# A change to a kernel

A Trainium2 kernel in raw Bass. Each change is traced through the code before it is run; then its result is given, and at the end why.

## The inputs

From the reference program:

~~~python
D_MODEL = 1024
BATCH = 1
SEQ = 512
DEPTH = 2
GRID_W = 64
CTX_LEN = 256
EPS = 1e-6
LN_EPS = 64e-5
MIX_W = D_MODEL
CHUNK = 128
A_GROUPS = 4
A_WIDTH = MIX_W // 2
A_GDIM = A_WIDTH // A_GROUPS
B_HEAD = 64
B_WIDTH = MIX_W // 2
B_HEADS = B_WIDTH // B_HEAD
DECAY_LORA = 64
AAA_LORA = 64
GATE_LORA = 128
C_WIDTH = MIX_W
C_HEADS = 4
C_HEAD = C_WIDTH // C_HEADS
QKV_BLOCK = 4
C_CHUNK = 128
D_FF = 2816
N_EVEN = (DEPTH + 1) // 2
N_ODD = DEPTH // 2
AB_IN = 2 * A_WIDTH + 3 * B_WIDTH + 2 * DECAY_LORA + 2 * AAA_LORA + GATE_LORA
C_IN = 2 * C_WIDTH + 4 * C_HEADS
_first_inputs = first_inputs
_narrow_inputs = first_inputs
DN_HEADS = 4
DN_DK = 128
DN_DV = 128
DN_QK = DN_HEADS * DN_DK
DN_V = DN_HEADS * DN_DV
DN_CONV = 5
CHUNK_2 = 64
N_DIR = 2
CF_WIDTH = 512
CF_CONV = 31
N_BRANCH = 2
D_IN = sum(SIZES)
_drawn_inputs = setup_inputs
def setup_inputs(seed=0):
    out = dict(first_inputs(seed))
    for name, value in second_inputs(seed + 1).items():
        if name != "x":
            out[name + "_2"] = value
    return out
def setup_inputs(seed=0):
    import zlib
    import numpy as np
    out = dict(_drawn_inputs(seed))
    spreads = {}
    factors = {'dn_norm_w_2': 3.445,
     'cf_conv_b_2': 8.0,
     'cf_ln_w_2': 5.789,
     'cf_ln_b_2': 8.0,
     'gate_b_2': 8.0}
    for name, (base, spread) in spreads.items():
        noise = np.random.default_rng([zlib.crc32(name.encode()), seed]).standard_normal(out[name].shape)
        drawn = base * np.exp(spread * noise) if base else spread * noise
        out[name] = __import__('jax').numpy.asarray(drawn.astype(out[name].dtype))
    for name, factor in factors.items():
        out[name] = (out[name] * factor).astype(out[name].dtype)
    return out
~~~

## The kernel

This version passes the check below. Parts that the changes do not touch are left out, as marked.

~~~python
from contextlib import ExitStack, contextmanager
import math
import concourse.bass as bass
from concourse import mybir
F32 = mybir.dt.float32
F32R = mybir.dt.float32r
U32 = mybir.dt.uint32
ALU = mybir.AluOpType
ACT = mybir.ActivationFunctionType
AX = mybir.AxisListType.X
P = 128
D = 1024
KD = D // P
CTX, LAT = 256, 512
# ... lines 15 to 19 left out
RC = 64
RDECAY = math.exp(-0.5)
MC = 128
# ... lines 23 to 39 left out
    before = [s < t, s > t]
# ... lines 41 to 82 left out
        self.sem = sem
# ... lines 84 to 86 left out
        if who.turn is None or self not in who.per:
# ... lines 88 to 97 left out
    def wait_ge(self, sig, n=1):
        self.e.wait_ge(sig.sem, sig.due(self, n))
# ... lines 100 to 117 left out
def build(nc, A, out, ctx):
    SIGNALS.clear()
    V, S, G, M = nc.vector, nc.scalar, nc.gpsimd, nc.tensor
# ... lines 121 to 127 left out
    def parts_at(name, n, before=0):
# ... lines 129 to 153 left out
    wh_ab = [parts_at(f"w_high_ab{i}", D, 8 * J4 + D * i if i < 3 else 3 * J4)[:, :] for i in range(SLOTS)]
    HH_FFN, WH_FFN = 21808, 28720
    hh_ffn = tiles8(parts_at("h_high_ffn", A8, HH_FFN))
    wh_ffn = [parts_at(f"w_high_ffn{i}", D, WH_FFN + D * i)[:, :] for i in range(SLOTS)]
    hh_m = tiles8(parts_at("h_high_m", A8, 2 * A8 + 2 * L8))
    wh_m = [parts_at(f"w_high_m{i}", D, 2 * A8 + L8 + D * i)[:, :] for i in range(SLOTS)]
# ... lines 160 to 163 left out
    wh_c = [h_low[:, D * i:D * i + D] for i in range(SLOTS)]
    mix_high = tiles8(parts_at("mix_high", A8, 3 * J4))
    mix_low = [parts_at(f"mix_low{i}", J4, at)[:, :].rearrange("p (k t) -> p k t", k=4) for i, at in enumerate((0, 9 * J4))]
    wh_a = [parts_at(f"w_high_a{i}", D, 6 * J4 + D * i if i < 3 else 8 * J4)[:, :] for i in range(SLOTS)]
# ... lines 168 to 172 left out
    wh_d = [parts_at(f"w_high_d{i}", D, at)[:, :] for i, at in enumerate((24 * LAT, 26 * LAT, 31480, 31480 + D))]
    wh_b = [parts_at(f"w_high_b{i}", D, 16 * LAT + D * i)[:, :] for i in range(SLOTS)]
# ... lines 175 to 181 left out
    arena = sb("arena", ARENA)
# ... lines 183 to 202 left out
    phase_done = signal("phase_done")
    sq_ready = signal("squares_ready")
    sum_ready = signal("sums_ready")
    ms_ready = signal("mean_squares_ready")
    root_ready = signal("roots_ready")
    scaled = signal("scaled_ready")
    moved = signal("inputs_moved")
    dve_step = signal("dve_step")
# ... lines 211 to 215 left out
    made = signal("dve_made")
# ... lines 217 to 220 left out
    to_dve = signal("act_to_dve")
# ... lines 222 to 225 left out
    def link(e, step, ins):
        ins.then_inc(step.sem, 1)
        e.wait_ge(step)
# ... lines 229 to 380 left out
    def rms_act(act, src, scratch, n, segs, rt, added=False, between=None):
        lo, hi = segs[0][0], segs[-1][0] + segs[-1][1]
        for k in range(n):
            if added:
                act.wait_ge(to_act)
            S.activation(scratch(k)[:, lo:hi], src(k)[:, lo:hi], ACT.Square).then_inc(sq_ready.sem, 1)
        if between:
            between()
        act.wait_ge(ms_ready)
        S.activation(rt[:, lo:hi], rt[:, lo:hi], ACT.Sqrt).then_inc(root_ready.sem, 1)
    def rms_pe(pe, scratch, n, segs, matrix=ones):
        for k in range(n):
            pe.wait_ge(sq_ready)
# ... lines 394 to 397 left out
    def rms_dve(dve, segs, rt, scale, eps=EPS):
        dve.wait_ge(sum_ready)
        for seg in segs:
            ins = V.tensor_scalar(rt[:, seg[0]:seg[0] + seg[1]], psum[4 + (seg[0] == 0)][:, 0:seg[1]], scale, eps,
                                  ALU.mult, ALU.add)
        ins.then_inc(ms_ready.sem, 1)
        dve.wait_ge(root_ready)
# ... lines 405 to 420 left out
    def norm_spread_pe(pe, segs):
        lo, hi = extent(segs)
        pe.wait_ge(cols_ready)
        for c in range(lo // P, hi // P):
            ins = M.matmul(RT[:, P * c:P * c + P], norm_cols[:, c:c + 1].to_broadcast([P, P]), ident, start=True, stop=True)
        ins.then_inc(rt_spread.sem, 1)
    def y_sums_pe(pe, sq, segs):
        pe.wait_ge(y_summed)
        token_sums_pe(pe, 0, 2, sq(0), segs)
        pe.wait_ge(y_squared, KD)
        token_sums_pe(pe, 1, 2, sq(KD - 1), segs)
# ... lines 432 to 449 left out
    def norm_root_act(act, segs):
        lo, hi = extent(segs)
        S.activation(spare, ones[:, 0:1], ACT.Sqrt)
        act.wait_ge(ms_ready)
        t = norm_cols[:, lo // P:hi // P]
        S.activation(t, t, ACT.Sqrt).then_inc(root_ready.sem, 1)
    def x_square_act(act, k, segs):
        lo, hi = extent(segs)
        act.wait_ge(to_act)
        S.activation(hT[:, k, lo:hi], xT[:, k, lo:hi], ACT.Square).then_inc(x_squared.sem, 1)
# ... lines 460 to 470 left out
    def norm_roots_dve(dve, segs, n):
# ... lines 472 to 476 left out
        if n > 1:
            link(dve, dve_step, V.tensor_reduce(t, sums.rearrange("p (c k) -> p c k", k=n), AX, ALU.add))
            sums = t
        V.tensor_scalar(t, sums, 1.0 / D, EPS, ALU.mult, ALU.add).then_inc(ms_ready.sem, 1)
        dve.wait_ge(root_ready)
# ... lines 482 to 493 left out
    def prenorm_split_dve(dve, segs, high):
# ... lines 495 to 497 left out
        for at, n in reversed(segs):
            tokens = slice(at, at + n)
            for k in range(KD + 1):
                if k < KD:
                    V.tensor_tensor(hT[:, k, tokens], xT[:, k, tokens], RT[:, tokens], ALU.mult).then_inc(scaled.sem, 1)
                if k:
                    dve.wait_ge(to_dve)
                    V.tensor_tensor(hlT[:, k - 1, tokens], hT[:, k - 1, tokens], high[:, k - 1, tokens].bitcast(F32),
                                    ALU.subtract).then_inc(h_ready.sem, 1)
    def prenorm_split_act(act, segs, which, high):
        for seg in reversed(segs):
            at = slice(seg[0], seg[0] + seg[1])
            for k in range(KD):
                act.wait_ge(scaled)
                for out in (high, hT):
                    ins = S.activation(out[:, k, at], hT[:, k, at], ACT.Identity, bias=mod_col(which + 1, k, seg),
                                       scale=mod_col(which, k, seg))
                ins.then_inc(to_dve.sem, 1)
# ... lines 516 to 525 left out
    def prenorm_dve(dve, segs, rt, weight=None):
        rms_dve(dve, segs, rt, 1.0 / D)
# ... lines 528 to 534 left out
    def prenorm_act(act, segs, which):
        for k in range(KD):
            act.wait_ge(scaled)
            for seg in segs:
                t = hT[:, k, seg[0]:seg[0] + seg[1]]
                ins = S.activation(t, t, ACT.Identity, bias=mod_col(which + 1, k, seg), scale=mod_col(which, k, seg))
            ins.then_inc(to_dve.sem, 1)
    ADA_GROUPS, ADA_FIRST, ADA_EARLY = 2 * 6 * D // 512, 2 * D // 512, 6
# ... lines 543 to 594 left out
    def ada_dve(dve, bank, lo, hi):
        dve.wait_ge(ada_done)
        link(dve, dve_step, V.tensor_tensor(mods[:, 2 * lo:2 * hi].rearrange("p (n s) -> p n s", s=2),
                                            bank[:, 2 * lo:2 * hi].rearrange("p (n s) -> p n s", s=2),
                                            cols("ada_b", lo, hi - lo).unsqueeze(2).to_broadcast([P, hi - lo, 2]),
                                            ALU.add))
    def modv_first_dve():
        mod = mods[:, 0:96].rearrange("p (i k s) -> p i k s", i=6, s=2)
        mv = modv[:, :].rearrange("p (i k s) -> p i k s", i=6, s=2)
        V.scalar_tensor_tensor(mv[:, 0], mod[:, 1], 1.0, cols("mix_pre", 0, 8).unsqueeze(2).to_broadcast([P, 8, 2]),
                               ALU.add, ALU.mult)
        return V.tensor_copy(mv[:, 1], mod[:, 0])
    def modv_dve(dve, layer):
        mod = mods[:, 96 * layer:96 * layer + 96].rearrange("p (i k s) -> p i k s", i=6, s=2)
        mv = modv[:, :].rearrange("p (i k s) -> p i k s", i=6, s=2)
        for a, pre, post in ((0, "mix_pre", "mix_post"), (3, "ffn_pre", "ffn_post")):
            wpre = cols(pre, 8 * layer, 8).unsqueeze(2).to_broadcast([P, 8, 2])
            wpost = cols(post, 8 * layer, 8).unsqueeze(2).to_broadcast([P, 8, 2])
# ... lines 613 to 621 left out
    GT = [GT0, take4(room)]
# ... lines 623 to 719 left out
    def mixer_ab_in_act(act):
# ... lines 721 to 743 left out
        act.wait_ge(ms_ready)
        S.activation(vstat[:, 0:24], vstat[:, 0:24], ACT.Sqrt).then_inc(root_ready.sem, 1)
# ... lines 746 to 751 left out
        for i in range(12):
# ... lines 753 to 762 left out
            if 0 <= j < 4:
                if j >= 2:
                    act.wait_ge(kk_summed)
                S.activation(bprod[j % 2], kT[:, j, :], ACT.Square, scale=cols("b_kk", j)).then_inc(kk_squared.sem, 1)
# ... lines 767 to 769 left out
        act.wait_ge(ms_ready)
        S.activation(kk_cols, kk_cols, ACT.Sqrt).then_inc(root_ready.sem, 1)
    def mixer_ab_in_dve(dve):
# ... lines 773 to 796 left out
        V.tensor_scalar(kk_cols, KK_SUMS, 1e-12, None, ALU.max).then_inc(ms_ready.sem, 1)
        dve.wait_ge(root_ready)
# ... lines 799 to 805 left out
    def spatial_dve(dve):
# ... lines 807 to 810 left out
        link(dve, dve_step, V.tensor_reduce(vstat[:, 0:24], groups(vsq), AX, ALU.add))
        V.tensor_scalar(vstat[:, 0:24], vstat[:, 0:24], 1.0 / P, EPS, ALU.mult, ALU.add).then_inc(ms_ready.sem, 1)
        dve.wait_ge(root_ready)
        link(dve, dve_step, V.reciprocal(vstat[:, 0:24], vstat[:, 0:24]))
        V.tensor_tensor(groups(vtok), groups(vtok), vstat[:, 0:24].unsqueeze(2).to_broadcast([P, 24, P]),
                        ALU.mult).then_inc(values_ready.sem, 1)
        for g in range(4):
            dve.wait_ge(prod)
            for bank, seg in ((psum[6], BOTH[0]), (psum[4], BOTH[1])):
                n = seg[1] // P
                ins = V.scalar_tensor_tensor(vz[:, seg[0]:seg[0] + seg[1]].rearrange("p (n t) -> p n t", n=n),
                                             bank[:, 0:seg[1]].rearrange("p (n t) -> p n t", n=n), cols("a_gv", g),
                                             bs_rep[:, P * g:P * g + P].unsqueeze(1).to_broadcast([P, n, P]),
# ... lines 824 to 833 left out
    def lora_pe(pe):
        def spread_kk(j):
# ... lines 836 to 839 left out
            for c in range(6):
                for h in range(2):
                    at = 12 * j + 2 * c + h
                    ins = M.matmul(KK_RT[HALF[h], P * c:P * c + P], kk_cols[:, at:at + 1].to_broadcast([P, 64]), ident,
# ... lines 844 to 932 left out
    X = scan_take(512).rearrange("p (j h t) -> p j h t", j=4, h=2)
# ... lines 934 to 1123 left out
    def rwkv_act(act):
        def exps(i):
            for d in range(2):
# ... lines 1127 to 1129 left out
                S.activation(EM[d][:, :, 1 - d:65 - d], g, ACT.Exp, scale=-RDECAY)
                S.activation(PM[:, d], g, ACT.Exp, scale=RDECAY).then_inc(exps_ready.sem, 1)
# ... lines 1132 to 1168 left out
    def rwkv_dve(dve):
# ... lines 1170 to 1182 left out
        def update(s, lv):
            V.copy_predicated(X[:, 2 * s:2 * s + 2].rearrange("p j h t -> p h j t"),
                              level_mask[lv].unsqueeze(1).unsqueeze(1).to_broadcast([P, 2, 2, RC]),
                              pair(s, P, P).rearrange("p h (j t) -> p h j t", j=2)).then_inc(x_ready.sem, 1)
        def couplings(s):
            V.tensor_tensor(NT[:, :, 2 * s:2 * s + 2, :], pair(s, 0, P).rearrange("p h (j t) -> p h j t", j=2),
                            both_mask.unsqueeze(1).unsqueeze(1).to_broadcast([P, 2, 2, RC]), ALU.mult)\
                .then_inc(nt_ready.sem, 1)
        def keep_scores_b(i):
            dve.wait_ge(scores_done)
            V.tensor_tensor(SC0[i % 2], SCORES[0].rearrange("p (d j t) -> p d j t", d=2, j=4),
                            incl_mask.unsqueeze(2).to_broadcast([P, 2, 4, RC]), ALU.mult).then_inc(scores_read.sem, 1)
        def keep_scores_k(i, d):
            dve.wait_ge(scores_done)
            V.tensor_tensor(SC1[i % 2][d], SCORES[1 + d].rearrange("p (j a t) -> p j a t", j=4, a=2),
                            order_mask[d].unsqueeze(1).to_broadcast([P, 4, 2, RC]), ALU.mult)\
                .then_inc(scores_read.sem, 1)
        def take_state(i, d):
# ... lines 1201 to 1203 left out
            V.tensor_tensor(ST[d], ST[d], PCOL[i % 3][d].unsqueeze(2).to_broadcast([P, 4, RC]), ALU.mult)
# ... lines 1205 to 1211 left out
        def last_update(i, s):
            dve.wait_ge(dx_done)
            V.copy_predicated(XT[i % 2][:, 2 * s:2 * s + 2].rearrange("p j d t -> p j (d t)"),
                              last_mask.unsqueeze(1).to_broadcast([P, 2, P]),
# ... lines 1216 to 1261 left out
    def rwkv_pool(pool):
        for i in range(NCH):
            for s in range(2):
                if i:
                    pool.wait_ge(p_done, 1 if s else 9)
                G.tensor_copy(X[:, 2 * s:2 * s + 2].rearrange("p j h t -> p (j h) t"),
                              ident64.unsqueeze(1).to_broadcast([P, 4, RC])).then_inc(x_filled.sem, 1)
    def rwkv_out_pe(pe):
        pe.wait_ge(made)
# ... lines 1271 to 1285 left out
    def rwkv_out_act(act):
# ... lines 1287 to 1293 left out
        act.wait_ge(ms_ready)
        S.activation(ystat[:, 48:96], ystat[:, 48:96], ACT.Sqrt).then_inc(root_ready.sem, 1)
        for i in range(2):
            split_high_act(act, first + i, wh_a)
        for j in range(4):
            act.wait_ge(prod_act)
            for seg in BOTH:
                ins = S.activation(GT[1][:, j, seg[0]:seg[0] + seg[1]], bank_of(act.tiles % 2, seg), ACT.Identity,
                                   bias=cols("b_ln_b", j), scale=cols("b_ln_g", j))
# ... lines 1303 to 1328 left out
    def rwkv_out_dve(dve):
        y = yacc.rearrange("p n j v -> p (n j) v")
        sq = flat(GT[0]).rearrange("p (m v) -> p m v", v=RC)
        link(dve, dve_step, V.tensor_reduce(ystat[:, 0:48], y, AX, ALU.add))
        link(dve, dve_step, V.tensor_scalar(ystat[:, 0:48], ystat[:, 0:48], 1.0 / RC, None, ALU.mult))
        spread = lambda a: ystat[:, a:a + 48].unsqueeze(2).to_broadcast([P, 48, RC])
        link(dve, dve_step, V.tensor_tensor(y, y, spread(0), ALU.subtract))
        link(dve, dve_step, V.tensor_tensor(sq, y, y, ALU.mult))
        link(dve, dve_step, V.tensor_reduce(ystat[:, 48:96], sq, AX, ALU.add))
        V.tensor_scalar(ystat[:, 48:96], ystat[:, 48:96], 1.0 / RC, LN_EPS, ALU.mult, ALU.add).then_inc(ms_ready.sem, 1)
        dve.wait_ge(root_ready)
        link(dve, dve_step, V.reciprocal(ystat[:, 48:96], ystat[:, 48:96]))
        V.tensor_tensor(y, y, spread(48), ALU.mult).then_inc(made.sem, 1)
# ... lines 1342 to 1368 left out
    def keep_squared(dst, sq, segs, which):
        def evict(i, p):
            for seg in segs:
                ins = S.activation(sq(i)[:, seg[0]:seg[0] + seg[1]], bank_of(p, seg), ACT.Square)
            ins.then_inc(y_squared.sem, 1)
            for seg in segs:
                ins = S.activation(dst(i)[:, seg[0]:seg[0] + seg[1]], bank_of(p, seg), ACT.Identity,
                                   scale=mod_col(which, i, seg))
# ... lines 1377 to 1619 left out
    def latent_up_act(act, first):
        act.wait_ge(grid_clear)
        for t in range(KF):
# ... lines 1623 to 1629 left out
            S.activation(grid_room(q), a, ACT.Identity, scale=cols("ffn_conv", KF * 13 + t)).then_inc(a_read.sem, 1)
# ... lines 1631 to 1678 left out
    NL = LAT // MC
# ... lines 1680 to 1682 left out
    VONE = 257
    vflat = mroom.take(NC6 * 4 * VONE)
    vtk = vflat.rearrange("p (c h v) -> p c h v", c=NC6, h=4)
    hacc = mroom.take(NL * D).rearrange("p (c f) -> p c f", c=NL)
# ... lines 1687 to 1698 left out
    mstat = mroom.take(16)
    mrt = mroom.take(T)
    bdm = [mroom.take(3 * P) for _ in range(2)]
    rows = Room(0, NL * D, flat(hacc))
# ... lines 1703 to 1742 left out
        for seg in segs:
            a, b = seg[0], seg[0] + seg[1]
            ins = V.scalar_tensor_tensor(dst[:, a + 1:b], src[:, a:b - 1], w(0), dst[:, a + 1:b], ALU.mult, ALU.add)
        link(dve, step, ins)
        for seg in segs:
            a, b = seg[0], seg[0] + seg[1]
            ins = V.scalar_tensor_tensor(dst[:, a:b - 1], src[:, a + 1:b], w(2), dst[:, a:b - 1], ALU.mult, ALU.add)
        return ins
    def mlstm_in_dve(dve):
        for k in range(KD):
            dve.wait_ge(tile_read)
            shift3_dve(dve, xmT[:, k, :], xcT[:, k, :], lambda tap: cols("c_conv", 8 * tap + k), BOTH, dve_step)\
                .then_inc(to_act.sem, 1)
        tile_read.skip(dve, 9)
    def mlstm_mid_pe(pe):
        for n in range(KD):
            pe.wait_ge(made)
            w = bdm[n % 2]
            for src, m in ((xmT, 2), (xcT, 1)):
                pe.wait_ge(tile_read)
                for c in range(NC6):
                    p = pe.tiles % 2
                    dst = psum[2 * p + 1][:, P * c:P * c + P] if c < 2 else psum[2 * p][:, P * (c - 2):P * (c - 1)]
                    ins = M.matmul(dst, src[:, n, P * c:P * c + P], w[:, P * m:P * m + P], start=True, stop=True)
                ins.then_inc(prod_act.sem, 1)
                pe.tiles += 1
            pe.wait_ge(tile_read)
            p = pe.tiles % 2
            for m in range(2):
                ins = M.matmul(psum[2 * p + m][:, :], w[:, P * m:P * m + P], xcT[:, n, CTX:T], start=True, stop=True)
            ins.then_inc(prod_act.sem, 1)
            pe.tiles += 1
        pe.wait_ge(made)
        pe.wait_ge(made_act)
        for c in range(NC6):
            for i, r in enumerate((RA, RW, RX, RK)):
                dst = psum[6][:, 32 * c + 8 * i:32 * c + 8 * i + 8].rearrange("p (d h) -> p d h", d=2)
                M.matmul(dst, r[0:64, P * c:P * c + P], ident[0:64, 0:64].rearrange("p (d r) -> p d r", d=2)[:, :, 0:4],
                         start=True, stop=True)
        for u in range(8):
            row = 32 * (u // 4) + u % 4
            ins = M.matmul(psum[7][:, 6 * u:6 * u + 6], ident[0:64, row:row + 1].to_broadcast([64, P]),
                           mrow[0:64, 12:18], start=True, stop=True)
        ins.then_inc(prod.sem, 1)
    def mlstm_mid_act(act):
        r = slice(0, 64)
        act.wait_ge(to_act)
        link(act, act_step, S.activation(RW[r, :], RX[r, :], ACT.Abs))
        S.activation(RW[r, :], RW[r, :], ACT.Exp, scale=-1.0).then_inc(to_dve.sem, 1)
        act.wait_ge(to_act)
        S.activation(RW[r, :], RW[r, :], ACT.Ln).then_inc(to_dve.sem, 1)
        for n in range(KD):
            for what, scale in (("v", 1.0), ("k", C_SCALE)):
                act.wait_ge(prod_act)
                p, at = act.tiles % 2, slice(P * (n % 2), P * (n % 2) + P)
                dst = vtk[:, :, n // 2, at] if what == "v" else ktk[:, :, P * n:P * n + P]
                S.activation(dst[:, 0:2], psum[2 * p + 1][:, 0:256].rearrange("p (c f) -> p c f", c=2),
                             ACT.Identity, scale=scale)
                S.activation(dst[:, 2:6], psum[2 * p][:, :].rearrange("p (c f) -> p c f", c=4),
                             ACT.Identity, scale=scale).then_inc(tile_read.sem, 1)
                act.tiles += 1
            act.wait_ge(prod_act)
            p = act.tiles % 2
            S.activation(qstage(n), psum[2 * p][:, :], ACT.Identity)
            S.activation(kqT[:, n, :], psum[2 * p + 1][:, :], ACT.Identity, scale=C_SCALE).then_inc(tile_read.sem, 1)
            act.tiles += 1
        act.wait_ge(to_act)
        S.activation(RW[r, :], RW[r, :], ACT.Exp, scale=-1.0)
        S.activation(RX[r, :], RX[r, :], ACT.Exp, scale=-1.0)
        S.activation(mrow[r, 12:18], mrow[r, 12:18], ACT.Exp, scale=-1.0)
        S.activation(RK[r, :], RK[r, :], ACT.Exp).then_inc(made_act.sem, 1)
    C_SCALE = 1.0 / 16.0
    def qstage(n):
        return xmT[:, n, CTX:T]
    def mlstm_mid_dve(dve):
        r = slice(0, 64)
        loaded(dve, 9)
        V.tensor_copy(RX[r, :], RX[64:128, :]).then_inc(to_act.sem, 1)
        V.memset(mrow[r, 0:24], 0.0)
        V.memset(RM[r, :], 1.0)
# ... lines 1823 to 1828 stand in the diff
                ins = V.tensor_tensor(bdm[n % 2][:, P * a:P * a + P].rearrange("p (g o) -> p g o", o=4),
                                      bdw[:, a, n, :].unsqueeze(1).to_broadcast([P, 32, 4]),
                                      diag4.rearrange("p (g o) -> p g o", o=4), ALU.mult)
            ins.then_inc(made.sem, 1)
        weights(0)
        weights(1)
        dve.wait_ge(to_dve)
        V.tensor_scalar(RW[r, :], RW[r, :], 1.0, None, ALU.add).then_inc(to_act.sem, 1)
        dve.wait_ge(to_dve)
        link(dve, dve_step, V.scalar_tensor_tensor(RB[r, :], RX[r, :], 0.0, RW[r, :], ALU.min, ALU.subtract))
        for c in range(NC6):
            for d, q in enumerate((slice(0, 32), slice(32, 64))):
                s = RB[q, P * c:P * c + P]
                o = RM[q, 0:P]
                if d:
                    s = s[:, ::-1]
                ins = V.tensor_tensor_scan(s, o, s, 0.0, ALU.mult, ALU.add)
        link(dve, dve_step, ins)
        link(dve, dve_step, V.tensor_tensor(RA[r, :], RA[r, :], RB[r, :], ALU.subtract))
        for i in range(NC6):
            for d, q in enumerate((slice(0, 32), slice(32, 64))):
                c = mchunk(d, i)
                src, dst = RA[q, P * c:P * c + P], RK[q, P * c:P * c + P]
                if d:
                    src, dst = src[:, ::-1], dst[:, ::-1]
                end = P * c + (0 if d else P - 1)
                link(dve, dve_step, V.tensor_tensor_scan(dst, RM[q, 0:P], src, mrow[q, c:c + 1], ALU.mult, ALU.max))
                link(dve, dve_step, V.tensor_copy(mrow[q, 6 + c:7 + c], RK[q, end:end + 1]))
                if i < NC6 - 1:
                    nx = mchunk(d, i + 1)
                    link(dve, dve_step, V.tensor_tensor(mrow[q, nx:nx + 1], RB[q, end:end + 1], RK[q, end:end + 1],
                                                        ALU.add))
        for n in range(2, KD):
            dve.wait_ge(tile_read, 3)
            weights(n)
        dve.wait_ge(tile_read, 6)
        for h in range(4):
            V.memset(state(1, h), 0.0)
        chunks = lambda t: t[r, :].rearrange("p (c t) -> p c t", c=NC6)
        per = lambda at: mrow[r, at:at + 6].unsqueeze(2).to_broadcast([64, NC6, P])
        link(dve, dve_step, V.tensor_tensor(chunks(RW), chunks(RK), per(0), ALU.subtract))
        link(dve, dve_step, V.tensor_tensor(RX[r, :], RB[r, :], RK[r, :], ALU.add))
        link(dve, dve_step, V.tensor_tensor(mrow[r, 12:18], mrow[r, 6:12], mrow[r, 0:6], ALU.subtract))
        link(dve, dve_step, V.tensor_copy(RM[r, :], RK[r, :]))
        V.tensor_tensor(chunks(RK), chunks(RA), per(6), ALU.subtract).then_inc(to_act.sem, 1)
        V.engine_nop().then_inc(made.sem, 1)
        dve.wait_ge(prod)
        V.tensor_copy(ctk.rearrange("p c q d h -> p (c q d h)"), psum[6][:, 0:192])
        V.tensor_copy(csb.rearrange("p u c -> p (u c)"), psum[7][:, 0:48])
    def mchunk(d, i):
        return i if d == 0 else (1 - i if i < 2 else 7 - i)
    UNITS = [(i, d, h) for i in range(NC6) for d in range(2) for h in range(4)]
    def mlstm_scan_pe(pe):
        def first(u):
            i, d, h = UNITS[u]
            c, b = mchunk(d, i), psum[4 * (u % 2)]
            if c < 2:
                return
            row = 32 * d + h
            ins = M.matmul(b[:, P:2 * P], ident[0:64, row:row + 1].to_broadcast([64, P]), RM[0:64, P * c:P * c + P],
                           start=True, stop=True)
            for a in range(2 if i < 4 else 0):
                ins = M.matmul(b[:, 0:P], kqT[:, 2 * h + a, P * (c - 2):P * (c - 1)], q_at(2 * h + a, c),
                               start=(a == 0), stop=(a == 1))
            ins.then_inc(prod.sem, 1)
        def second(u):
            i, d, h = UNITS[u]
            c, b = mchunk(d, i), psum[4 * (u % 2):4 * (u % 2) + 4]
            if u >= 2:
                pe.wait_ge(unit_read)
            pe.wait_ge(made_act)
            v, st = vtk[:, c, h], state(d, h)
            if c >= 2:
                pe.wait_ge(made)
                M.matmul(b[1][:, 0:256], stb[u % 2], v[:, 0:256], start=True, stop=True)
                M.matmul(b[3][:, 300:301], stb[u % 2], ones[:, 0:1], start=True, stop=True)
                for a in range(2):
                    M.matmul(b[1][:, 256:512], q_at(2 * h + a, c), st[:, a, :], start=(a == 0), stop=(a == 1))
                for a in range(2):
                    M.matmul(b[3][:, 301:302], q_at(2 * h + a, c), nvec[:, 2 * (4 * d + h) + a:2 * (4 * d + h) + a + 1],
                             start=(a == 0), stop=(a == 1))
            for a in range(2):
                ins = M.matmul(b[2 + a][:, 0:VONE], kwb[u % 2][:, P * a:P * a + P], v, start=True, stop=True)
            ins.then_inc(prod.sem, 1)
        for u in range(len(UNITS) + 1):
            if u < len(UNITS):
                first(u)
            if u:
# ... lines 1917 to 1922 stand in the diff
            c = mchunk(d, i)
            if u >= 2:
                act.wait_ge(unit_read)
            S.activation(kwb[u % 2], ktk[:, c, 256 * h:256 * h + 256], ACT.Identity, scale=ctk[:, c, 3, d, h:h + 1])\
                .then_inc(made_act.sem, 1)
            if c >= 2:
                act.wait_ge(to_act)
                if i < 4:
                    S.activation(kept_scores(c, h), psum[4 * (u % 2)][:, 0:P], ACT.Identity)
                S.activation(eb[u % 2], tb[u % 2], ACT.Exp, bias=ctk[:, c, 0, d, h:h + 1], scale=-1.0)\
                    .then_inc(to_dve.sem, 1)
# ... lines 1934 to 1939 stand in the diff
                             scale=ctk[:, c, 1, d, h:h + 1]).then_inc(to_dve.sem, 1)
        for u in range(len(UNITS) + 1):
            if u < len(UNITS):
                first(u)
            if u:
                second(u - 1)
    unit_read, prod_read = signal("unit_through"), signal("unit_products_seen")
    def mlstm_scan_dve(dve):
        seen = set()
        def first(u):
            i, d, h = UNITS[u]
            c, b = mchunk(d, i), psum[4 * (u % 2)]
            if c < 2:
                return
            dve.wait_ge(prod)
            V.tensor_tensor(tb[u % 2], b[:, P:2 * P], neg128[d], ALU.subtract).then_inc(to_act.sem, 1)
            dve.wait_ge(to_dve)
            scores = b[:, 0:P] if i < 4 else kept_scores(c, h)
            V.tensor_tensor(stb[u % 2], scores, eb[u % 2], ALU.mult).then_inc(made.sem, 1)
        def second(u):
            i, d, h = UNITS[u]
            c, b, m = mchunk(d, i), psum[4 * (u % 2):4 * (u % 2) + 4], 4 * d + h
            dve.wait_ge(prod)
            den = dens[u % 2]
            if c >= 2:
                dve.e.sem_inc(prod_read.sem, 1)
                link(dve, dve_step, V.tensor_copy(den[:, 2:4], b[3][:, 300:302]))
                link(dve, dve_step, V.scalar_tensor_tensor(den[:, 0:1], den[:, 3:4], ctk[:, c, 1, d, h:h + 1], den[:, 2:3],
                                                           ALU.mult, ALU.add))
                link(dve, dve_step, V.tensor_scalar(den[:, 1:2], den[:, 0:1], -1.0, ctk[:, c, 2, d, h:h + 1],
                                                    ALU.mult, ALU.max))
                link(dve, dve_step, V.tensor_tensor(den[:, 0:1], den[:, 0:1], den[:, 1:2], ALU.max))
                link(dve, dve_step, V.reciprocal(den[:, 1:2], den[:, 0:1]))
            k_sums = banks[:, 2048 * (u % 2) + 1024:2048 * (u % 2) + 2048].rearrange("p (a v) -> p a v", a=2)
            V.scalar_tensor_tensor(nvec[:, 2 * m:2 * m + 2], nvec[:, 2 * m:2 * m + 2], csb[:, m, c:c + 1], k_sums[:, :, 256],
                                   ALU.mult, ALU.add)
            ins = V.scalar_tensor_tensor(state(d, h), state(d, h), csb[:, m, c:c + 1], k_sums[:, :, 0:256],
                                         ALU.mult, ALU.add)
            if c >= 2:
                dve.wait_ge(to_dve)
                link(dve, dve_step, V.tensor_tensor(t1b[u % 2], t1b[u % 2], b[1][:, 0:256], ALU.add))
                dst = hacc[:, c - 2, 256 * h:256 * h + 256]
                if (c, h) in seen:
                    ins = V.scalar_tensor_tensor(dst, t1b[u % 2], den[:, 1:2], dst, ALU.mult, ALU.add)
                else:
                    seen.add((c, h))
                    ins = V.tensor_scalar(dst, t1b[u % 2], den[:, 1:2], None, ALU.mult)
            link(dve, unit_read, ins)
        for u in range(len(UNITS) + 1):
            if u < len(UNITS):
                first(u)
            if u:
                second(u - 1)
    def c_out_pe(pe):
        block_starts["c_out"] = pe.items
        split_parts_pe(pe, KD, wh_c, lambda k, seg: (z_high[:, k, :], z_low[:, k, :]), LATENT, (KD,), h_ready)
    def c_out_act(act):
        first, keep_tile = block_starts["c_out"], keep_squared(lambda k: xmT[:, k, :], lambda k: ysq1[:, k, :], LATENT, 2)
        for n in range(KD):
            act.wait_ge(part_made)
            S.activation(z_high[:, n, :], zT[:, n, :], ACT.Identity).then_inc(part_split.sem, 1)
        for n in range(KD):
            if n + 2 < KD:
                split_high_act(act, first + n + 2, wh_c)
            act.wait_ge(item_done)
            keep_tile(n, act.tiles % 2).then_inc(tile_read.sem, 1)
            act.tiles += 1
    def c_out_dve(dve):
        first, total = block_starts["c_out"], ysq1[:, 0, CTX:T]
        for n in range(KD):
            if n + 2 < KD:
                split_low_dve(dve, first + n + 2, wh_c)
            if 1 <= n < KD - 1:
                dve.wait_ge(y_squared, 2 if n == 1 else 1)
                ins = V.tensor_tensor(total, total, ysq1[:, n, CTX:T], ALU.add)
                if n < KD - 2:
                    link(dve, dve_step, ins)
                else:
# ... lines 2018 to 2025 stand in the diff
                ins = M.matmul(psum[4 + n % 2][:, P * c:P * c + P], hacc[:, c, P * n:P * n + P], ident, start=True, stop=True)
            ins.then_inc(prod.sem, 1)
# ... lines 2028 to 2049 stand in the diff
            dve.wait_ge(prod)
            dve.wait_ge(to_dve)
            t = xcT[:, n, CTX:T]
            link(dve, bonus_read, V.scalar_tensor_tensor(t, psum[4 + n % 2][:, :], cols("c_norm", n), t, ALU.mult, ALU.add))
            V.tensor_tensor(zT[:, n, :], t, zT[:, n, :], ALU.mult).then_inc(part_made.sem, 1)
            if n:
                z_low_dve(dve, n - 1)
        z_low_dve(dve, KD - 1)
    def z_low_dve(dve, n):
        dve.wait_ge(part_split)
        V.tensor_tensor(z_low[:, n, :], zT[:, n, :], z_high[:, n, :].bitcast(F32), ALU.subtract).then_inc(h_ready.sem, 1)
    ysq1 = vflat[:, 0:KD * T].rearrange("p (k t) -> p k t", k=KD)
    droom = Room()
    half = lambda n: droom.take(n * LAT).rearrange("p (k t) -> p k t", k=n)
    qkvT = half(12)
    zaT = half(4)
    ktok, vtok2, oacc = (droom.take(NL * 512).rearrange("p (c h v) -> p c h v", c=NL, h=4) for _ in range(3))
    dmask = droom.take(NDC)
    incl_d = [dmask[:, 0:P], dmask[:, P:2 * P]]
    neg_d = [dmask[:, 2 * P:3 * P], dmask[:, 3 * P:4 * P]]
    lev_d = [[dmask[:, 4 * P + 32 * (5 * d + lv):4 * P + 32 * (5 * d + lv) + 32] for lv in range(5)] for d in range(2)]
    eye32 = dmask[:, 4 * P + 320:4 * P + 352]
    wab = droom.take(KD * 32).rearrange("p (k n) -> p k n", k=KD)
    alog = droom.take(16)
    cols4 = lambda: droom.take(32).rearrange("p (c m) -> p c m", c=NL)
    gl, beta, gx, Gc, Gt, eG, kdc, dl = (cols4() for _ in range(8))
    dstat = droom.take(16)
    drt = droom.take(T)
    d_at = droom.at
    aroom = Room(d_at)
    fraw = [aroom.take(LAT + 4) for _ in range(2)]
    sqb = [aroom.take(LAT) for _ in range(2)]
    sgb = [aroom.take(LAT) for _ in range(2)]
    roots = aroom.take(32)
    sroomd = Room(d_at)
    f4 = lambda: sroomd.take(4 * P).rearrange("p (h t) -> p h t", h=4)
    RHd, STd, KDC, DM, XTd, AT0, AT1, LT0, LT1, QD0, QD1 = ([f4() for _ in range(2)] for _ in range(11))
    AT, LT, QD = ([[a[d], b[d]] for d in range(2)] for a, b in ((AT0, AT1), (LT0, LT1), (QD0, QD1)))
    PMd, X64 = ([sroomd.take(256).rearrange("p (h t) -> p h t", h=4) for _ in range(2)] for _ in range(2))
    Xd, XTs = ([sroomd.take(128).rearrange("p (h t) -> p h t", h=4) for _ in range(2)] for _ in range(2))
    nbeta = flat(wab)[:, 0:32].rearrange("p (c m) -> p c m", c=NL)
    conv_room = Room(sroomd.at)
    cpad = [conv_room.take(LAT + 30) for _ in range(4)]
    assert conv_room.at == 31480
    ccT = xT[:, :, 0:CTX].rearrange("p (i a) t -> p i a t", a=2)
    halves2 = lambda t: t.rearrange("p (a t) -> p a t", a=2)
    broom = Room(d_at)
    assert d_at == BRANCH_AT
    bh = lambda n: broom.take(n * LAT).rearrange("p (k t) -> p k t", k=n)
    gatesT = bh(16)
    zbT = bh(4)
    cfsq = bh(4)
    assert broom.at <= sroomd.at
    osq = qkvT[:, 0:4, :].rearrange("p k t -> p (k t)")
    t2b = [qkvT[:, i, :] for i in range(2)]
    delta_through, val_used = signal("delta_step_through"), signal("values_used")
    ab_summed, ab_kept = signal("ab_strips_summed"), signal("ab_strips_kept")
    ab_done, gx_ready, gl_act, gl_ready = signal("ab_done"), signal("gx_ready"), signal("gl_from_act"), signal("gl_ready")
    cum_done, cum_ready = signal("cumulated_done"), signal("cumulated_ready")
    taps_ready, sq_used, v_ready = signal("short_conv_ready"), signal("squares_used"), signal("value_head_ready")
    roots_back, rt_done, rt_read = signal("roots_inverted"), signal("roots_spread"), signal("roots_read")
    turn_done, turn_read = signal("head_turned"), signal("head_turn_read")
    conv_step = signal("conv_step")
    o_scaled, o_turned = signal("delta_rows_scaled"), signal("delta_rows_turned")
    cc_ready, cc_summed, cc_centered = signal("conv_ready_all"), signal("conv_summed"), signal("conv_centered")
    cc_sq, cc_sq_summed, cc_scaled = signal("conv_squared"), signal("conv_squares_summed"), signal("conv_scaled")
    cc_silu = signal("conv_silu")
    def delta_load_sp(sp, l):
        if l == 0:
            sp.e.dma_start(dmask, A["delta_masks"][:, 0:NDC]).then_inc(extra_in.sem, 16)
        for dst, src in ((wab, A[f"ab_cols{l}"]), (alog, A[f"decay_rows{l}"].partition_broadcast(P))):
            sp.e.dma_start(dst, src).then_inc(extra_in.sem, 16)
    assert aroom.at <= HH_D and HH_D + 2 * L8 <= ARENA and WH_FFN + 4 * D <= ARENA
    def delta_split_act(act, ready, high):
        for k in range(KD):
            if ready:
                act.wait_ge(to_act)
            S.activation(high[:, k, :], hT[:, k, CTX:T], ACT.Identity).then_inc(to_dve.sem, 1)
    def delta_split_dve(dve, high, low):
        for k in range(KD):
            dve.wait_ge(to_dve)
# ... lines 2131 to 2150 left out
    def delta_in_pe(pe, l):
# ... lines 2152 to 2158 left out
        def ab_turn():
            pe.wait_ge(ab_kept)
            for c in range(NL):
# ... lines 2162 to 2171 left out
        def sums(j):
            pe.wait_ge(sq_ready)
            for c in range(NL):
# ... lines 2175 to 2177 left out
        def spread_roots(n):
# ... lines 2179 to 2182 left out
            for c in range(NL):
                at = 4 * HEADS[n] + c
                ins = M.matmul(ROOTS_BANK[n % 2][:, P * c:P * c + P], roots[:, at:at + 1].to_broadcast([P, P]), ident,
                               start=True, stop=True)
            ins.then_inc(rt_done.sem, 1)
        def turn(n):
# ... lines 2189 to 2193 left out
            for c in range(NL):
# ... lines 2195 to 2215 left out
    def delta_in_act(act, l):
        first = block_starts["delta", l]
        split_high_act(act, first + 1, wh_d)
        def decays():
            act.wait_ge(gx_ready)
            S.activation(beta, psum[4][:, 0:64].rearrange("p (c a m) -> p c a m", c=NL, a=2)[:, :, 1, :], ACT.Sigmoid)
            link(act, act_step, S.activation(alog[:, 0:8], alog[:, 0:8], ACT.Exp))
            link(act, act_step, S.activation(gl, gx, ACT.Abs))
            link(act, act_step, S.activation(gl, gl, ACT.Exp, scale=-1.0))
            S.activation(gl, gl, ACT.Ln, bias=ones[:, 0:1]).then_inc(gl_act.sem, 1)
        def keep_turned(n):
            act.wait_ge(turn_done)
            dst = (vtok2 if n < 4 else ktok)[:, :, n % 4, :]
            S.activation(dst, TURN_BANK[n % 2].rearrange("p (c v) -> p c v", c=NL), ACT.Identity)\
                .then_inc(turn_read.sem, 1)
        for i in range(24):
# ... lines 2232 to 2238 left out
            elif m is None:
                S.activation(fraw[i % 2][:, 2:2 + LAT], bank, ACT.Identity)
                ins = S.activation(qkvT[:, j, :], bank, ACT.Identity, scale=cols("qkv_conv", 12 * (5 * l + 2) + j))
# ... lines 2242 to 2252 left out
            if 3 <= i <= 14:
# ... lines 2254 to 2258 left out
                else:
# ... lines 2260 to 2262 left out
                    S.activation(sqb[j % 2], qkvT[:, j, :], ACT.Square).then_inc(sq_ready.sem, 1)
# ... lines 2264 to 2270 left out
            if i == 14:
                act.wait_ge(ms_ready)
                S.activation(roots, roots, ACT.Sqrt).then_inc(root_ready.sem, 1)
# ... lines 2274 to 2278 left out
    def delta_prenorm_dve(dve, l):
# ... lines 2280 to 2282 left out
        for k in range(KD + 1):
# ... lines 2284 to 2286 left out
            if k:
                dve.wait_ge(to_dve)
                V.tensor_tensor(hl_d[:, k - 1, :], hT[:, k - 1, CTX:T], hh_d[:, k - 1, :].bitcast(F32), ALU.subtract)                    .then_inc(h_ready.sem, 1)
    def delta_in_dve(dve, l):
# ... lines 2291 to 2299 left out
        for i in range(24):
# ... lines 2301 to 2315 left out
            if i == 1:
                loaded(dve, 12 + 2 * l)
                dve.wait_ge(ab_done)
                V.tensor_tensor(gx, psum[4][:, 0:64].rearrange("p (c a m) -> p c a m", c=NL, a=2)[:, :, 0, :],
                                alog[:, 8:16].unsqueeze(1).to_broadcast([P, NL, 8]), ALU.add).then_inc(gx_ready.sem, 1)
            if i == 3:
                dve.wait_ge(gl_act)
                link(dve, dve_step, V.scalar_tensor_tensor(gl, gx, 0.0, gl, ALU.max, ALU.add))
                V.scalar_tensor_tensor(gl, gl, -1.0, alog[:, 0:8].unsqueeze(1).to_broadcast([P, NL, 8]),
                                       ALU.mult, ALU.mult).then_inc(gl_ready.sem, 1)
            if i == 6:
                dve.wait_ge(cum_done)
                by_chunk = lambda t: t.rearrange("p c (d h) -> p d c h", d=2)
                V.tensor_copy(by_chunk(Gc), psum[6][:, 0:32].rearrange("p (d c h) -> p d c h", d=2, c=NL))
                link(dve, dve_step, V.tensor_copy(by_chunk(Gt), psum[6][:, 32:64].rearrange("p (d c h) -> p d c h", d=2, c=NL)))
                V.tensor_scalar(gx, Gc, -1.0, None, ALU.mult)
                V.tensor_tensor(kdc, Gt, Gc, ALU.subtract).then_inc(cum_ready.sem, 1)
            if i == 13:
                dve.wait_ge(sq_used, 8)
                V.tensor_scalar(roots[:, 0:16], psum[7][:, 0:16], float(P), P * EPS, ALU.mult, ALU.add)
                V.tensor_scalar(roots[:, 16:32], psum[7][:, 16:32], 1.0, EPS, ALU.mult, ALU.add).then_inc(ms_ready.sem, 1)
            if i == 14:
                dve.wait_ge(root_ready)
# ... lines 2339 to 2362 left out
    def dchunk(d, i):
        return i if d == 0 else NL - 1 - i
# ... lines 2365 to 2372 left out
    def delta_scan_pe(pe):
        def decay(i, d):
# ... lines 2375 to 2377 left out
            head_mm(DB[d][1], lambda h: gl[:, c, 4 * d + h:4 * d + h + 1].to_broadcast([P, P]), lambda h: incl_d[d])\
# ... lines 2379 to 2451 left out
        for i in range(NL):
            more = i + 1 < NL
# ... lines 2454 to 2502 left out
    def delta_scan_act(act):
        def scaled(out, src, scale):
            for h in range(4):
                ins = S.activation(out[:, h, :], src[:, h, :], ACT.Identity, scale=scale(h))
            return ins
        def clear(d):
            S.activation(Xd[d], eye32.unsqueeze(1).to_broadcast([P, 4, 32]), ACT.Identity).then_inc(x_clear.sem, 1)
# ... lines 2510 to 2550 left out
        for i in range(NL):
            more = i + 1 < NL
# ... lines 2553 to 2574 left out
    def delta_scan_dve(dve):
        every = lambda t, c, d: t[:, c, 4 * d:4 * d + 4].unsqueeze(2).to_broadcast([P, 4, P])
# ... lines 2577 to 2579 left out
        def decay_mask(d):
            dve.wait_ge(dm_ready)
            V.tensor_tensor(DM[d], heads(DB[d][1]), neg_d[d].unsqueeze(1).to_broadcast([P, 4, P]), ALU.add)\
# ... lines 2583 to 2596 left out
        def update(d, lv):
# ... lines 2598 to 2600 left out
            link(dve, dve_step, V.copy_predicated(Xd[d], lev_d[d][lv].bitcast(U32).unsqueeze(1).to_broadcast([P, 4, 32]),
# ... lines 2602 to 2627 left out
        for i in range(NL):
            more = i + 1 < NL
# ... lines 2630 to 2674 left out
    def delta_every(t, i, d):
        return t[:, dchunk(d, i), 4 * d:4 * d + 4].unsqueeze(2).to_broadcast([P, 4, P])
# ... lines 2677 to 2679 left out
    def delta_take_rows(dve, i, d):
        dve.wait_ge(rows_done)
        c = dchunk(d, i)
        if 2 * i < NL:
            return V.tensor_copy(oacc[:, c], heads(DB[d][3]))
        return V.tensor_tensor(oacc[:, c], oacc[:, c], heads(DB[d][3]), ALU.add)
    def branch_pe(pe, l):
        block_starts["branch", l] = pe.items
        def turn_rows():
            pe.wait_ge(o_scaled)
            for h in range(4):
                for c in range(NL):
# ... lines 2692 to 2699 left out
        for i in range(20):
            split_product_pe(pe, 1, wh_b, part(hh_b, CTX), part(hlT), LATENT, lead=None if i else h_ready)
            if i == 0:
                for d in range(2):
                    delta_rows(pe, NL - 1, d)
# ... lines 2705 to 2713 left out
    def branch_act(act, l):
# ... lines 2715 to 2717 left out
        rh_ready.skip(act, 2 * (NL - 1))
# ... lines 2719 to 2721 left out
        for i in range(20):
# ... lines 2723 to 2731 left out
            if i == 2:
                act.wait_ge(ms_ready)
                S.activation(dstat, dstat, ACT.Sqrt).then_inc(root_ready.sem, 1)
            if i == CC + 3:
                act.wait_ge(cc_centered)
                S.activation(cfsq.rearrange("p i (a t) -> p i a t", a=2), ccT, ACT.Square).then_inc(cc_sq.sem, 1)
            if i == CC + 5:
                act.wait_ge(ms_ready)
                S.activation(drt[:, 0:LAT], drt[:, 0:LAT], ACT.Sqrt).then_inc(root_ready.sem, 1)
# ... lines 2741 to 2748 left out
            if i == CC + 7:
                act.wait_ge(cc_scaled)
                for j in range(4):
                    S.activation(ccT[:, j], ccT[:, j], ACT.Silu, bias=cols("cf_ln_b", 4 * l + j),
                                 scale=cols("cf_ln_w", 4 * l + j)).then_inc(cc_silu.sem, 1)
    def branch_dve(dve, l):
        first = block_starts["branch", l]
        mean = drt[:, 0:LAT]
        spread = halves2(mean).unsqueeze(1).to_broadcast([P, 4, 2, CTX])
        o = oacc.rearrange("p c h v -> p (c h) v")
        for d in range(2):
            delta_solved(dve, NL - 1, d)
        split_low_dve(dve, first, wh_b)
        for k in range(KD):
            dve.wait_ge(to_dve)
# ... lines 2764 to 2766 left out
        for d in range(2):
            ins = delta_take_rows(dve, NL - 1, d)
        link(dve, dve_step, ins)
        for i in range(20):
# ... lines 2771 to 2777 left out
            if i == 1:
                sq = osq.rearrange("p (m v) -> p m v", v=P)
                link(dve, dve_step, V.tensor_tensor(sq, o, o, ALU.mult))
                link(dve, dve_step, V.tensor_reduce(dstat, sq, AX, ALU.add))
                V.tensor_scalar(dstat, dstat, 1.0 / P, EPS, ALU.mult, ALU.add).then_inc(ms_ready.sem, 1)
            if i == 3:
                dve.wait_ge(root_ready)
                link(dve, dve_step, V.reciprocal(dstat, dstat))
                V.tensor_tensor(o, o, dstat.unsqueeze(2).to_broadcast([P, 16, P]), ALU.mult).then_inc(o_scaled.sem, 1)
# ... lines 2787 to 2795 left out
            if i == CC + 5:
                dve.wait_ge(cc_sq_summed)
                V.tensor_scalar(mean, psum[7][:, :], 1.0 / 512, EPS, ALU.mult, ALU.add).then_inc(ms_ready.sem, 1)
            if i == CC + 6:
                dve.wait_ge(root_ready)
# ... lines 2801 to 3071 left out
    def _(e):
# ... lines 3073 to 3076 left out
        V.tensor_reduce(row_sum, ident.rearrange("p (j c) -> p c j", j=4), AX, ALU.add).then_inc(ada_clear.sem, 1)
# ... lines 3078 to 3080 left out
        split_dve(dve, BOTH, hh_ab, to_dve)
# ... lines 3082 to 3155 left out
def lay_out(I):
# ... lines 3157 to 3182 left out
    gates = np.zeros((D, 4, 32), w.dtype)
    gates[:, :, 0:4] = w[:, 2 * D:].reshape(D, 4, 4)
    L["c_in"] = tiles_of(np.concatenate([w[:, :2 * D], gates.reshape(D, P)], 1))
# ... lines 3186 to 3191 left out
    for l in range(2):
# ... lines 3193 to 3196 left out
        val, glu, rest = w[:, 2064:2576].reshape(D, 4, P), w[:, 2576:3088].reshape(D, 4, P), w[:, 3088:]
        L[f"d_branch{l}"] = tiles_of(np.concatenate([np.stack([glu, val], 2).reshape(D, 1024), rest], 1))
# ... lines 3199 to 3201 left out
    for l in range(2):
        L[f"ada_w{l}"] = np.ascontiguousarray(I["ada_w"][l].reshape(2, 4, P, 12, 2, 256).transpose(3, 4, 0, 2, 1, 5))\
            .reshape(48, P, 1024)
        up = I["ffn_up"][l].reshape(D, 2, KF, P).transpose(0, 2, 1, 3).reshape(D, 2 * DFF)
# ... lines 3206 to 3208 left out
def down_blocks(w):
    import numpy as np
    full = np.concatenate([w, np.zeros((2 * P, D), w.dtype)])
    t = tiles_of(full)
    return np.ascontiguousarray(t.reshape(KD, P, 3, 8 * P).transpose(0, 2, 1, 3)).reshape(24, P, 8 * P)
def kernel(**inputs):
# ... lines 3215 to 3227 left out
    return np.ascontiguousarray(got.transpose(1, 0, 2).reshape(D, LAT).T).reshape(1, LAT, D)
~~~

## The check

Each version is built for the chip and then run in the instruction-level simulator with its race detector on. The run must end, and the outputs must be finite and agree with the reference within bounds. A version can fail by a data race, a semaphore race, a deadlock, NaN or inf, wrong values, a read of memory that it has not written, or a refusal by the build. The simulator fills memory that was never written with NaN and refuses most reads of bytes that still belong to an earlier tile.

## Change 1, to the kernel above

~~~diff
--- before.py
+++ after.py
@@ -1823,6 +1823,7 @@
         for h in range(4):
             V.memset(state(0, h), 0.0)
         V.memset(vtk[:, :, :, 256:VONE], 1.0)
+        V.memset(mstat, 0.0)
         link(dve, dve_step, V.memset(nvec, 0.0))
         def weights(n):
             for a in range(3):
@@ -1917,6 +1918,11 @@
                 second(u - 1)
     def q_at(n, c):
         return xmT[:, n, P * c:P * c + P]
+    def head_squares_act(u):
+        i, d, h = UNITS[u]
+        c = mchunk(d, i) - 2
+        return S.activation(vtk[:, u % 2, 0, 0:256], hacc[:, c, 256 * h:256 * h + 256], ACT.Square,
+                            accum_out=mstat[:, 4 * c + h:4 * c + h + 1])
     def mlstm_scan_act(act):
         def first(u):
             i, d, h = UNITS[u]
@@ -1934,6 +1940,8 @@
         def second(u):
             i, d, h = UNITS[u]
             c = mchunk(d, i)
+            if 33 <= u < len(UNITS) - 1:
+                head_squares_act(u - 1)
             if c >= 2:
                 act.wait_ge(prod_read)
                 S.activation(t1b[u % 2], psum[4 * (u % 2) + 1][:, 256:512], ACT.Identity,
@@ -2018,8 +2026,9 @@
                     ins.then_inc(y_summed.sem, 1)
         y_squared.skip(dve, 1)
     def mlstm_out_pe(pe):
-        pe.wait_ge(made)
         for n in range(KD):
+            if n % 2 == 0:
+                pe.wait_ge(made)
             if n >= 2:
                 pe.wait_ge(bonus_read)
             for c in range(NL):
@@ -2028,22 +2037,23 @@
         bonus_read.skip(pe, 2)
     def mlstm_out_act(act):
         blocks_from(act, block_starts["c_out"])
+        head_squares_act(len(UNITS) - 2)
+        head_squares_act(len(UNITS) - 1).then_inc(sq_ready.sem, 1)
+        act.wait_ge(ms_ready)
+        S.activation(mstat, mstat, ACT.Sqrt).then_inc(root_ready.sem, 1)
         for n in range(KD):
             S.activation(xcT[:, n, CTX:T], xcT[:, n, CTX:T], ACT.Identity, scale=cols("c_skip", n))\
                 .then_inc(to_dve.sem, 1)
-        act.wait_ge(ms_ready)
-        S.activation(mstat, mstat, ACT.Sqrt).then_inc(root_ready.sem, 1)
         for i in range(2):
             split_high_act(act, block_starts["c_out"] + i, wh_c)
     def mlstm_out_dve(dve):
-        h4 = hacc.rearrange("p c (h v) -> p (c h) v", h=4)
-        sq = vflat[:, 0:NL * D].rearrange("p (m v) -> p m v", v=256)
-        link(dve, dve_step, V.tensor_tensor(sq, h4, h4, ALU.mult))
-        link(dve, dve_step, V.tensor_reduce(mstat, sq, AX, ALU.add))
+        dve.wait_ge(sq_ready)
         V.tensor_scalar(mstat, mstat, 1.0 / 256, EPS, ALU.mult, ALU.add).then_inc(ms_ready.sem, 1)
         dve.wait_ge(root_ready)
         link(dve, dve_step, V.reciprocal(mstat, mstat))
-        V.tensor_tensor(h4, h4, mstat.unsqueeze(2).to_broadcast([P, 16, 256]), ALU.mult).then_inc(made.sem, 1)
+        for h in range(4):
+            t, scale = hacc[:, :, 256 * h:256 * h + 256], mstat.rearrange("p (c h) -> p c h", h=4)[:, :, h]
+            V.tensor_tensor(t, t, scale.unsqueeze(2).to_broadcast([P, NL, 256]), ALU.mult).then_inc(made.sem, 1)
         for i in range(2):
             split_low_dve(dve, block_starts["c_out"] + i, wh_c)
         for n in range(KD):
~~~

### Trace

1. Hunks in order.
   - mid_dve adds `V.memset(mstat, 0.0)`.
   - New `head_squares_act(u)`: reads a 256-wide `hacc` slice, writes `vtk[:, u % 2, 0, 0:256]`, accumulates into one `mstat` column.
   - scan_act `second(u)` calls it with `u - 1` for 33 <= u < 47.
   - out_pe waits `made` at n = 0, 2, 4, 6 instead of once.
   - out_act squares units 46 and 47, increments `sq_ready`, and takes the root before the `c_skip` scalings.
   - out_dve drops its square and reduce, waits `sq_ready`, and scales `hacc` per head with four `made` increments.

2. Coverage. `UNITS` has 48 entries, u = 8i + 4d + h. Units 32-35 have c = 4, 36-39 c = 3, 40-43 c = 5, 44-47 c = 2. The first visits are units 16-31. Each (c, h) is therefore final in 32-47. In-loop calls cover 32..45, and out_act covers 46 and 47. Columns `4 * c + h` with c in 0..3 give 0..15, each once. The sums are complete.

3. Does the in-loop square read finished `hacc`? ACT order is `first(u + 1)`, then `second(u)`. `first(v)` waits `unit_read` for v >= 2, so its count is v - 1, meaning units 0..v-2. For u = 33, `first(34)` gives count 33, units 0..32, and unit 32 is squared. For u = 40, unit 39 is covered. For u = 46, `first(47)` gives count 46, units 0..45, and unit 45 is squared. `link(dve, unit_read, ins)` puts the increment on the `hacc` write itself. The slice that DVE writes next, unit u's, is at another h or c, which is disjoint. This closes.

4. Scratch. `vtk` chunks 0 and 1 at h = 0 are read as `v` only by units with c < 2, which are units 0..15. Their products were consumed before `unit_read` reached 16. The ones column 256 is not touched. Two squares sharing a slot are both ACT writes, and DVE handshakes lie between them. Both operands are SBUF fp32 with 256 elements, and ScalarE has an accumulator output. `mstat` is 16 wide and zeroed in mid before the first sum.

5. Unit 46 in out_act. The last `second(47)` waits `prod_read`. DVE executes `dve.e.sem_inc(prod_read.sem, 1)` for unit 47 only after `link(dve, unit_read, ins)` of unit 46. Unit 46 is ordered.

6. Unit 47 in out_act. ACT supplies `t1b` through `to_dve`; DVE then adds and writes `hacc[:, 0, 768:1024]`. ACT next runs `blocks_from`, then the squares. ACT has made 46 `unit_read` waits for 48 increments, and no printed line adds another. Could a phase barrier close it? `mlstm_scan_act` `first(0)` reads `ctk` with no wait after mid_dve copies it, so a barrier exists between mid and scan. One between scan and out would fit `phase_done`, but those lines are left out. This stays open, leaning towards ordered.

7. `made`. DVE now increments four times and PE waits four times. PE's n = 0, 1 read head 0, columns 0..255; n = 2, 3 head 1; n = 6, 7 head 3. The slices match. Four increments against four waits leave the count balanced.

8. `vstat`-style root path. `ms_ready` and `root_ready` still get one increment and one wait. ACT does the `c_skip` scaling after the root; DVE waits `to_dve` only in the later loop, after its `root_ready` wait. No cycle: DVE waits `sq_ready`, ACT needs nothing from DVE before it.

9. `sq_ready` itself. A waiting engine computes its target by `sig.due(self, n)`, while increments go straight to `.sem`. Are counts kept per waiting engine by hand? `tile_read.skip(dve, 9)` follows eight DVE waits where ACT keeps 17 tiles. `y_squared.skip(dve, 1)` follows waits for seven of eight increments, and `bonus_read.skip(pe, 2)` follows six waits for eight. `rh_ready.skip(act, 2 * (NL - 1))` catches ACT up before it starts to wait. The target therefore counts an engine's own waits and skips, with no automatic view of the total.

10. Who waits `sq_ready` in printed code? PE does, in `rms_pe` and in delta's `sums(j)`. DVE never did. The new DVE wait comes with no skip. If any `rms_act` ran earlier, the semaphore already stands at that total, and DVE's target of 1 is met at once. `V.tensor_scalar(mstat, ...)` would then run against ACT's accumulations. Whether `rms_act` is called before this layer is in omitted lines.

11. The other side of the same signal. ACT's new increment raises the total by one, and PE neither waits it nor skips it in `mlstm_out_pe`. Take the total before as K with PE also at K; it becomes K + 1 with PE at K. The second model's `delta_in_act` issues `S.activation(sqb[j % 2], ..., ACT.Square).then_inc(sq_ready.sem, 1)` eight times, and PE's `sums(j)` waits once each. The first `sums` needs K + 1, already true before any delta square. The second needs K + 2, reached by the first square. PE thus reads `sqb[j % 2]` one square early throughout. The wait that ordered that read no longer does. A reset of semaphores and counts at a phase end could repair this, but no printed line does so; the skips at ends of phase functions argue against it.

12. Weighing. The squares, slices, scratch and `made` counts hold. The added `sq_ready` increment leaves PE's later waits stale by one, and DVE's own wait may be stale too; unit 47 rests on an unseen barrier. All three would appear as unordered SBUF accesses, before any wrong value is compared. The forecast is a data race, with doubt because the signal class and phase ends are left out.

Verdict before the run: it fails with a data race (chance of passing: 42 in 100).

### Result

The version failed with a data race.

~~~text
RaceCondition: Single-core race (core 0)
READ(arena) without proper synchronization with prior op WRITE(arena) which is Activation instruction #1060, but this READ is only synchronized with Activation instructions through #1059.
Prior Instruction I-21906 : ACT Activation wait:S[phase_done]>=36 out=[dt.float32@arena_set+20480:[[34512, 128], [1, 256]], dt.float32@arena_set+31771:[[34512, 128], [1, 1]]] in=[dt.float32@arena_set+27160:[[34512, 128], [1, 256]], 0, 1, 0] func=ActivationFunctionType.Square 
Current Instruction I-26335 : DVE TensorScalarPtr wait:S[squares_ready]>=1 out=[dt.float32@arena_set+31769:[[34512, 128], [1, 16]]] in=[dt.float32@arena_set+31769:[[34512, 128], [1, 16]], 0.00390625, 0.000001] op0=AluOpType.mult reverse0=False op1=AluOpType.add reverse1=False apply_transpose=False is_tensor_scalar_addr=False is_scalar_tensor_tensor=False is_tensor_tensor_scan=False negate_second_output=False  update:S[mean_squares_ready]++1
~~~

## Trying a fix

Step 10 found this fault. DVE's first-ever wait, `squares_ready>=1`, was met by old increments, likely from `rms_act`. DVE therefore knows ACT only through #1059 at the phase barrier, not #1060, unit 46's square into `mstat` column 2 (31771 - 31769). Step 11's surplus count for PE needs the same cure.

~~~diff
--- before.py
+++ after.py
@@ -2039,5 +2039,5 @@
         blocks_from(act, block_starts["c_out"])
         head_squares_act(len(UNITS) - 2)
-        head_squares_act(len(UNITS) - 1).then_inc(sq_ready.sem, 1)
+        head_squares_act(len(UNITS) - 1).then_inc(to_dve.sem, 1)
         act.wait_ge(ms_ready)
         S.activation(mstat, mstat, ACT.Sqrt).then_inc(root_ready.sem, 1)
@@ -2048,5 +2048,5 @@
             split_high_act(act, block_starts["c_out"] + i, wh_c)
     def mlstm_out_dve(dve):
-        dve.wait_ge(sq_ready)
+        dve.wait_ge(to_dve)
         V.tensor_scalar(mstat, mstat, 1.0 / 256, EPS, ALU.mult, ALU.add).then_inc(ms_ready.sem, 1)
         dve.wait_ge(root_ready)
~~~

`to_dve` already carries ACT's counts to DVE, and the printed scan code leaves it balanced. One more increment and one more wait keep it so. The eight `c_skip` increments follow `ms_ready`, hence follow DVE's new wait, so none can satisfy it. `sq_ready` returns to its old totals for PE. The message's `phase_done>=36` also supports the barrier that unit 47 needs. The risk left is a hidden later fault in scratch reuse or in the values. Chance of passing: 86 in 100.

The patched version passed the check.

The pass confirms that a wait on `to_dve` orders DVE's `mstat` access after both squares. It does not show where the earlier `squares_ready` increments came from; `rms_act` was a guess at left-out calls. The patch cures the fault and gives up neither an overlap nor a part of the change. PE's surplus count was never run alone, so its removal is not proven necessary; the patched version was not run on a chip.

## Why change 1 failed

The deciding rule comes from `self.e.wait_ge(sig.sem, sig.due(self, n))` and the message: the target follows the waiting engine's own count, so it orders a producer only if it includes every increment already made. Before the change DVE squared and reduced `hacc` itself under `link`, and needed no signal from ACT for the sums. A chip would be harmed: engines run independently, and a wait already met lets the DVE rewrite `mstat` while ACT still sums.

The trace in hindsight. Step 10 decided it: the DVE target of 1 is met at once, and the message prints exactly that target. Steps 9 to 11 leaned on the left-out signal class; step 10 also on unseen `rms_act` calls. In step 9, the lines in which ACT keeps the tiles are left out, but 17 agrees with the printed `c_in` layout, 2 * D + P = 2176 columns in tiles of 128, and with 8 + 9. Step 6 was left open; ACT's wait on `phase_done` at unit 46's square points to a barrier before this phase, and unit 47's square follows it. Its `hacc` read is then no third race as step 12 feared, which agrees with the pass. The second fault, step 11's PE waits stale by one, was not run alone; the patched version lacks it, since the added `sq_ready` increment is gone.

To carry over. When a change makes another engine wait on an existing cumulative signal, compare that engine's own target with all increments already made, and check what the added increment does to the old waiter's later targets.
